# A change to a kernel

A Trainium2 kernel in Tile. Each change is traced through the code before it is run; then its result is given, and at the end why.

## The inputs

From the reference program:

~~~python
D_MODEL = 1024
BATCH = 1
SEQ = 256
DEPTH = 2
HEAD_DIM = 64
EPS = 1e-6
SWA_Q_HEADS = 8
SWA_KV_HEADS = 2
SWA_GROUP = SWA_Q_HEADS // SWA_KV_HEADS
WINDOW = 128
BLOCK = 128
SWA_WIDTH = SWA_Q_HEADS * HEAD_DIM
KV_WIDTH = SWA_KV_HEADS * HEAD_DIM
SSM_WIDTH = D_MODEL // 2
SSM_GROUP_CH = 16
SSM_GROUPS = SSM_WIDTH // SSM_GROUP_CH
SSM_STATE = 64
DT_MIN = 0.001
DT_MAX = 0.1
EVEN_IN = SWA_WIDTH + 2 * KV_WIDTH + SSM_WIDTH
EVEN_MIX = SWA_WIDTH + SSM_WIDTH
SB_HEADS = D_MODEL // HEAD_DIM
SB_WIDTH = SB_HEADS * HEAD_DIM
SB_BLOCK = 128
D_FF = -(-8 * D_MODEL // (3 * 256)) * 256
N_EVEN = (DEPTH + 1) // 2
N_ODD = DEPTH // 2
DEPTH_2 = 1
M_HEADS = 4
M_HEAD_DIM = 128
M_WIDTH = M_HEADS * M_HEAD_DIM
CONV_W = 4
CHUNK = 128
A_HEADS = 8
A_HEAD_DIM = 64
A_WIDTH = A_HEADS * A_HEAD_DIM
DIL_PATTERNS = ((128, 1), (512, 4), (2048, 16))
N_BUCKETS = 32
MAX_DISTANCE = 2048
MIX_WIDTH = M_WIDTH + A_WIDTH
IN_COLS = 3 * M_WIDTH + 2 * M_HEADS + 3 * A_WIDTH
PEER_HEADS = 8
def setup_inputs(seed=0):
    out = dict(first_inputs(seed))
    for name, value in second_inputs(seed + 1).items():
        if name != "x":
            out[name + "_2"] = value
    return out
def setup_inputs(seed=0):
    import zlib
    import numpy as np
    out = dict(_drawn_inputs(seed))
    spreads = {}
    factors = {'even_norm': 7.186,
     'q_norm': 8.0,
     'k_norm': 8.0,
     'sinks': 4.777,
     'ssm_a_re': 8.0,
     'ssm_b_re': 3.072,
     'ssm_b_im': 3.118,
     'ssm_c_re': 3.052,
     'ssm_c_im': 3.043,
     'ssm_b_glu': 8.0,
     'odd_norm': 4.078,
     'norm1_g_2': 4.67,
     'conv_b_2': 6.433,
     'ig_b_2': 200.0,
     'mh_norm_g_2': 8.0,
     'skip_m_2': 8.0,
     'qn_g_2': 8.0,
     'kn_g_2': 8.0,
     'norm2_g_2': 8.0,
     'w_query_2': 5.814,
     'sub_keys1_2': 5.986,
     'sub_keys2_2': 5.9,
     'expert_u_2': 6.449,
     'expert_v_2': 5.792}
    for name, (base, spread) in spreads.items():
        noise = np.random.default_rng([zlib.crc32(name.encode()), seed]).standard_normal(out[name].shape)
        drawn = base * np.exp(spread * noise) if base else spread * noise
        out[name] = __import__('jax').numpy.asarray(drawn.astype(out[name].dtype))
    for name, factor in factors.items():
        out[name] = (out[name] * factor).astype(out[name].dtype)
    return out
~~~

## The kernel

This version passes the check below. Parts that the changes do not touch are left out, as marked.

~~~python
import math
from contextlib import ExitStack
import numpy as np
import concourse.bass as bass
import concourse.tile as tile
from concourse import mybir
from concourse._compat import with_exitstack
F32 = mybir.dt.float32
F32R = mybir.dt.float32r
BF16 = mybir.dt.bfloat16
I32 = mybir.dt.int32
U32 = mybir.dt.uint32
AF = mybir.ActivationFunctionType
OP = mybir.AluOpType
AX = mybir.AxisListType
# ... lines 16 to 21 left out
for _n, _w in (("a_re", 16), ("a_im", 16), ("ldt", 16), ("b_re", 256), ("b_im", 256), ("c_re", 256), ("c_im", 256),
# ... lines 23 to 35 left out
for _n, _w in (("q_norm", 64), ("k_norm", 64), ("sinks", 8), ("qn", 512), ("kn", 512), ("mh", 512), ("skip", 512)):
# ... lines 37 to 40 left out
LC = 4
# ... lines 42 to 45 left out
def tile_kernel(ctx: ExitStack, tc: tile.TileContext, x, w, eu, ev, pp, cst, rows, ifb, wif, bias, wqk, subk, out, stage=99, dbg=None):
# ... lines 47 to 49 left out
    V = nc.vector
    G = nc.gpsimd
    T = nc.tensor
    S = nc.sync
    def act(o, i, f, **k):
        return A.activation(o, i, f, **k)
    def cp(o, i):
        return A.activation(o, i, AF.Copy)
    def tt(o, a, b, op, e=None):
        return (e or V).tensor_tensor(o, a, b, op=op)
    def mul(o, a, b, e=None):
        return tt(o, a, b, OP.mult, e)
    def add(o, a, b, e=None):
        return tt(o, a, b, OP.add, e)
    def sub(o, a, b, e=None):
        return tt(o, a, b, OP.subtract, e)
# ... lines 66 to 68 left out
        return (e or V).tensor_scalar(o, a, s1, s2, op0=op0, op1=op1)
    def stt(o, a, s, b, op0, op1, **k):
        return V.scalar_tensor_tensor(o, a, s, b, op0=op0, op1=op1, **k)
    consts = ctx.enter_context(tc.tile_pool(name="consts", bufs=1))
    acts = ctx.enter_context(tc.tile_pool(name="acts", bufs=1))
    ring = ctx.enter_context(tc.tile_pool(name="ring", bufs=1))
# ... lines 75 to 78 left out
    class Stream:
# ... lines 80 to 83 left out
        def prefetch(self):
            self.ahead.append(self.load())
# ... lines 86 to 88 left out
            r = self.pool.tile([128, 1024], F32, name="raw", tag="raw", bufs=self.nraw)
# ... lines 90 to 105 left out
    wk = p1.enter_context(tc.tile_pool(name="wk", bufs=1))
    xt = [wk.tile([128, 1024], F32, name=f"x{j}") for j in range(2)]
# ... lines 108 to 129 left out
    W = Stream(w, ring, 4, "w", 3)
    bfp = lambda n: bfc[:, n * 128:(n + 1) * 128]
    bfc = wk.tile([128, 384], BF16, name="bfc")
    swab = wk.tile([128, 256], BF16, name="swab")
    ones = wk.tile([128, 128], F32, name="ones")
    ifb_t = wk.tile([4, 2], F32, name="ifb_t")
    def late_consts():
# ... lines 137 to 139 left out
        for n_, k_ in ((1, "mstrict"), (2, "mincl")):
            V.tensor_copy(bfp(n_), load_c(k_, wk, tag="ctmp", bufs=1))
        V.tensor_copy(swab, load_c("swa", wk, tag="ctmp", bufs=1))
    def rsqrt(y, v, n, nm, pool=wk, e=G):
        u = pool.tile([128, n], F32, name=nm + "u", tag="rs_u%d" % n, bufs=2)
        ts(y.bitcast(I32), v.bitcast(I32), -0.5, float(0x5F3759DF), OP.mult, OP.add, e)
        for _ in range(3):
# ... lines 147 to 156 left out
    def prep(gain, acc=None):
        gi = GAINS.index(gain)
        ss = wk.tile([128, 4], F32, name="nss", tag="nss", bufs=2)
        pb = [bank() for _ in range(4)]
# ... lines 161 to 168 left out
        for k in range(8):
            p = pb[k // 2][:, (k % 2) * 256:(k % 2 + 1) * 256]
            gk = gcol[:, gi, k:k + 1]
            act(xh[:, k], p, AF.Copy, scale=gk)
        for k in range(8):
            p = pb[k // 2][:, (k % 2) * 256:(k % 2 + 1) * 256]
            stt(xl[:, k], p, gcol[:, gi, k:k + 1], xh[:, k].bitcast(F32), OP.mult, OP.subtract)
        for j in range(2):
            for hf in range(2):
                sq = wk.tile([128, 512], F32, name="nsq", tag="nsq", bufs=1)
                act(sq, xt[j][:, hf * 512:(hf + 1) * 512], AF.Square, accum_out=ss[:, 2 * j + hf:2 * j + hf + 1])
        v = wk.tile([128, 2], F32, name="nv", tag="nv", bufs=2)
        s3 = ss.rearrange("p (j h) -> p j h", h=2)
        add(v, s3[:, :, 0], s3[:, :, 1], G)
        ts(v, v, 1.0 / 1024, EPS, OP.mult, OP.add, e=G)
        r = wk.tile([128, 2], F32, name="nr", tag="nr", bufs=2)
        rsqrt(r, v, 2, "n", wk)
        return r
    last_dg = [None]
    def rows_of(r):
        dg = wk.tile([128, 2, 128], F32, name="ndg", tag="ndg", bufs=1)
        for j in range(2):
            last_dg[0] = ts(dg[:, j], ident, r[:, j:j + 1], None, OP.mult, e=G)
        p = bank()
        T.matmul(p[:, 0:256], ones, dg.rearrange("p j t -> p (j t)"), start=True, stop=True)
        rb = wk.tile([128, 256], F32, name="nrb", tag="nrb", bufs=1)
        cp(rb, p[:, 0:256])
        return rb
    def mm_ws(p, hi, lo, off, kn, rh, rl, stride=128):
        seq = ((hi, rh), (lo, rh), (hi, rl))
        for a, (l, r) in enumerate(seq):
            for k in range(kn):
                T.matmul(p, l[:, off + k * stride:off + k * stride + 128], r[:, k, :],
                         start=(a == 0 and k == 0), stop=(a == 2 and k == kn - 1))
# ... lines 203 to 206 left out
    def xs_block(n=512, tag="mm"):
        ps = [bank(tag), bank(tag)]
        per = 1024 // n
        for u in range(8 // per):
            hi, lo = W.next()
# ... lines 212 to 218 left out
    def out_accum():
        return [[bank("acc", 4) for _ in range(2)] for _ in range(2)]
    def out_chunk(acc, oh, ol, first, last):
        out_chunks(acc, [(oh, ol)], first, last)
    def out_chunks(acc, os, first, last):
        ws = [W.next() for _ in os]
# ... lines 225 to 234 left out
    def even_layer(_):
        es = ExitStack()
        sb = es.enter_context(tc.tile_pool(name="sb", bufs=1))
        at = st = sb
        ppb = st.tile([128, 1024], F32, name="ppb", tag="ppb")
        dbt = sb.tile([128, 8], F32, name="dbt")
        u4 = sb.tile([128, 16, 4, 64], F32, name="u4")
        G.memset(u4[:, :, 0:3, :], 0.0)
        bcd = [st.tile([128, 16, LC, 2, 16], F32, name="bcd%d" % i, tag="bcd%d" % i) for i in range(2)]
        for i in range(2):
            G.memset(bcd[i], 0.0)
        clr = sb.tile([128, 2, 16, LC, 2, 16], F32, name="clr")
        G.memset(clr, 0.0)
        cbd = sb.tile([128, 2, 16, 2, 16], F32, name="cbd", tag="sc", bufs=1)
        G.memset(cbd, 0.0)
# ... lines 250 to 253 left out
        def exp_f32(o, x_):
# ... lines 255 to 257 left out
            ts(r_, x_, -87.0, 87.0, OP.max, OP.min)
# ... lines 259 to 274 left out
        ts(ki, ai, 1.0 / (2 * math.pi), None, OP.mult)
        V.tensor_copy(kf, ki)
        C1, C2 = 6.28125, 0.00193500518798828125
        C3 = 2 * math.pi - C1 - C2
# ... lines 279 to 281 left out
        ts(tmp, rr, math.pi, -2 * math.pi, OP.is_gt, OP.mult)
        add(rr, rr, tmp)
        ts(tmp, rr, -math.pi, 2 * math.pi, OP.is_lt, OP.mult)
# ... lines 285 to 288 left out
        act(sh, rr, AF.Sin, scale=0.5)
        mul(sh, sh, sh)
        ts(cs, sh, -2.0, 1.0, OP.mult, OP.add)
        def cmul(orr, oii, ar_, ai_, br_, bi_, shape, e=None):
            n_ = int(np.prod(shape[1:]))
            if e is G:
                b_ = st.tile([128, 4, 512], F32, name="cmG", tag="cmG")
# ... lines 296 to 298 left out
            if len(shape) == 3:
                t = [t_.rearrange("p (s q) -> p s q", s=shape[1]) for t_ in t]
            t1, t2, t3, t4 = t
            mul(t1, ar_, br_, e)
            mul(t2, ai_, bi_, e)
            mul(t3, ar_, bi_, e)
            mul(t4, ai_, br_, e)
            sub(orr, t1, t2, e)
            add(oii, t3, t4, e)
        mul(rho, mag, mag)
        mul(rho, rho, rho)
        pr = st.tile([128, 16, LC + 1], F32, name="pr")
        pi = st.tile([128, 16, LC + 1], F32, name="pi")
        G.memset(pr[:, :, 0:1], 1.0)
        G.memset(pi[:, :, 0:1], 0.0)
        mul(pr[:, :, 1], mag, cs)
        mul(pi[:, :, 1], mag, sn)
        for n in (1, 2):
            b3 = lambda t: t[:, :, n:n + 1].to_broadcast([128, 16, n])
            cmul(pr[:, :, n + 1:2 * n + 1], pi[:, :, n + 1:2 * n + 1], pr[:, :, 1:n + 1], pi[:, :, 1:n + 1],
                 b3(pr), b3(pi), [128, 16, n])
        lm1, den, wr, wi, t0, t1 = (t16(n) for n in ("lm1", "den", "wr", "wi", "t0", "t1"))
        lre, lim = pr[:, :, 1], pi[:, :, 1]
        ts(lm1, lre, -1.0, None, OP.add)
        mul(t0, a_re, a_re)
        mul(t1, a_im, a_im)
        add(den, t0, t1)
        V.reciprocal(den, den)
        mul(t0, lm1, a_re)
        mul(t1, lim, a_im)
        add(t0, t0, t1)
        mul(wr, t0, den)
        t2, t3 = t16("t2"), t16("t3")
        mul(t2, lim, a_re)
        mul(t3, lm1, a_im)
        sub(t2, t2, t3)
        mul(wi, t2, den)
        W.prefetch()
        r = prep("even_norm")
        uP = sb.tile([128, 4, LC, 64], F32, name="uP")
        tc_ = lambda t: t.rearrange("p (c t) -> p t c", t=LC)
        pu = []
        for m in range(4):
            hi, lo = W.next()
            p = bank()
            mm_ws(p[:, :256], hi, lo, 0, 8, xh, xl)
            pu.append(p)
            if m == 0:
                continue
            if m == 1:
                rb = rows_of(r)
            for i in ((0, 1) if m == 1 else (m,)):
                mul(uP[:, i], tc_(pu[i][:, :256]), tc_(rb))
            if m == 1:
                S.dma_start(ppb, pp[:, PP["b_re"][0]:PP["c_im"][1]])
                S.dma_start(dbt, pp[:, PP["d"][0]:PP["bglu"][1]])
        dump("u", uP)
        ud = dram.tile([512, 256], F32, name="ud")
        S.dma_start(ud.rearrange("(m q) t -> q m t", m=4), uP.rearrange("q m t c -> q m (t c)"))
        uds = ud.rearrange("(s q) t -> q s t", q=32)
        for d_ in range(LC):
            (S if d_ % 2 else A).dma_start(u4[d_ * 32:(d_ + 1) * 32, :, d_:LC].rearrange("q s t c -> q s (t c)"),
                                           uds[:, :, 0:256 - 64 * d_])
        with tc.issue_after(last_dg[0].ins):
            ec = sb.tile([128, 16, 64], F32, name="ec")
            es_ = sb.tile([128, 16, 64], F32, name="es")
            zr, zi = cs, sn
            for n in range(2):
                nr, ni = t16("zr%d" % n), t16("zi%d" % n)
                cmul(nr, ni, zr, zi, zr, zi, [128, 16], G)
                zr, zi = nr, ni
            G.memset(ec[:, :, 0:1], 1.0)
            G.memset(es_[:, :, 0:1], 0.0)
            n = 1
            while n < 64:
                bz = lambda t: t[:, :, None].to_broadcast([128, 16, n])
                cmul(ec[:, :, n:2 * n], es_[:, :, n:2 * n], ec[:, :, 0:n], es_[:, :, 0:n], bz(zr), bz(zi), [128, 16, n], G)
                if n < 32:
                    nr, ni = t16("zr%d" % (10 + n)), t16("zi%d" % (10 + n))
                    cmul(nr, ni, zr, zi, zr, zi, [128, 16], G)
# ... lines 379 to 384 stand in the diff
        qn_g, kn_g, sk = row_small("q_norm"), row_small("k_norm"), row_small("sinks")
        mul(kn_g, qn_g, kn_g)
        b_re, b_im, c_re, c_im = (ppb[:, i * 256:(i + 1) * 256].rearrange("p (s q) -> p s q", s=16) for i in range(4))
        bbt = st.tile([128, 2, 16, 16], F32, name="bbt", tag="bbt")
        bbr, bbi = bbt[:, 0], bbt[:, 1]
        bc = lambda t: t[:, :, None].to_broadcast([128, 16, 16])
        cmul(bbr, bbi, bc(wr), bc(wi), b_re, b_im, [128, 16, 16])
        cneg = st.tile([128, 16, 16], F32, name="cneg")
        ts(cneg, c_im, -1.0, None, OP.mult)
        def outer(outs, j0, terms, tags, e):
            bj = lambda t: t[:, :, j0:j0 + LC, None].to_broadcast([128, 16, LC, 16])
            bm = lambda t: t[:, :, None, :].to_broadcast([128, 16, LC, 16])
            for i, (p1_, m1_, p2_, m2_, op) in enumerate(terms):
                if tags is None:
                    b_ = st.tile([128, 2, 16, LC, 16], F32, name="cmG", tag="cmG")
                    q1, q2 = b_[:, 0], b_[:, 1]
                elif tags == "wk":
                    q1, q2 = (wk.tile([128, 2, 512], F32, name="oqw", tag="nxn", bufs=2).rearrange(
                        "p a (s j q) -> p (a s) j q", j=LC, q=16) for _ in range(2))
                else:
                    q1, q2 = (st.tile([128, 16, LC, 16], F32, name="oq%d" % k, tag="oq%d" % (tags[i] + k)) for k in range(2))
                mul(q1, bj(p1_), bm(m1_), e)
                mul(q2, bj(p2_), bm(m2_), e)
                for h in range(2):
# ... lines 409 to 415 stand in the diff
            G.tensor_copy(cbd[hs, 0, :, h], c_re[hs])
            G.tensor_copy(cbd[hs, 1, :, h], cneg[hs])
        rho_t = sb.tile([128, 16, 64], F32, name="rho_t")
# ... lines 419 to 425 stand in the diff
        return nxt
    def norm_heads(rq, ssv, ssq, r, n, pool, e):
        rbc = lambda t: t[:, :, None].to_broadcast([128, 2, n // 2])
        r2 = pool.tile([128, 2], F32, name="r2")
        mul(r2, r, r, e)
        s3 = ssv.rearrange("p (a b) -> p a b", a=2)
        mul(s3, ssq, rbc(r2), e)
        ts(ssv, ssv, 1.0 / 64, EPS, OP.mult, OP.add, e)
        rsqrt(rq, ssv, n, "q", pool, e)
# ... lines 435 to 445 stand in the diff
        qT = sb.tile([128, 4, 256], F32, name="qT", tag="qT")
        kT = sb.tile([128, 256], F32, name="kT")
        at = [{}, {}]
# ... lines 449 to 460 stand in the diff
            kn = sb.tile([128, 2, 64], F32, name="kn", tag="kn", bufs=2)
            mul(kn, H8(kvp[j][:, 0:128]), rq3[:, j, 8:10, None].to_broadcast([128, 2, 64]))
            mul(kn, kn, kn_g[:, None, :].to_broadcast([128, 2, 64]))
            at[j].update(qn=qn, kn=kn)
        def heads_T(j):
            js = slice(j * 128, (j + 1) * 128)
            qn, kn = at[j]["qn"], at[j]["kn"]
            p = transpose4([qn[:, 2 * i:2 * i + 2].rearrange("p a b -> p (a b)") for i in range(4)], "acc")
            act(qT[:, :, js], p.rearrange("p (c t) -> p c t", c=4), AF.Copy, scale=0.125)
            p = bank("acc")
            T.transpose(p[:, :128], kn.rearrange("p a b -> p (a b)"), ident)
            cp(kT[:, js], p[:, :128])
        def scores(j, b):
            n = 128 * (j + 1)
            js = slice(j * 128, (j + 1) * 128)
            per = 4 // (j + 1)
            pb = [bank("acc") for _ in range(2)]
            for a_ in range(2):
                rr = slice(a_ * 64, (a_ + 1) * 64)
                for i in range(per):
                    o = pb[a_][:, i * n:(i + 1) * n]
                    T.matmul(o, qT[rr, per * b + i, js], kT[rr, :n], start=i == 0, stop=False, skip_group_check=True)
                    T.matmul(o, bfp(0), swab[:, 256 - n:], start=False, stop=True, skip_group_check=True)
            at[j]["pb%d" % b] = pb
        def smax(j, b):
            n, per, pb = 128 * (j + 1), 4 // (j + 1), at[j]["pb%d" % b]
# ... lines 487 to 493 stand in the diff
                V.tensor_reduce(mx[:, a_::2], pb[a_][:, 0:per * n].rearrange("p (i s) -> p i s", i=per), axis=AX.X, op=OP.max)
            stt(nm, mx, -1.0, nsk[:, hs], OP.mult, OP.min)
            add(e8, sk[:, hs], nm)
        def exps(j, b):
            n, per, pb = 128 * (j + 1), 4 // (j + 1), at[j]["pb%d" % b]
            for a_ in range(2):
                for i in range(per):
                    h = 2 * (per * b + i) + a_
                    act(at[j]["sc"][:, h, :n], pb[a_][:, i * n:(i + 1) * n], AF.Exp, bias=at[j]["nm"][:, h:h + 1],
                        accum_out=at[j]["den"][:, h:h + 1])
            if b == j:
                act(at[j]["e8"], at[j]["e8"], AF.Exp)
        def recip(j):
            den, e8 = at[j]["den"], at[j]["e8"]
            add(den, den, e8)
# ... lines 509 to 517 stand in the diff
                p = transpose4([at[j]["sc"][:, 4 * q + k, i * 128:(i + 1) * 128] for k in range(4)], "acc")
                cp(pt[:, 4 * q:4 * q + 4], p.rearrange("p (h t) -> p h t", h=4))
            at[j]["pt%d" % i] = pt
        def values(j, i):
            if i == 0:
                at[j]["po"] = bank("acc")
            for a_ in range(2):
                T.matmul(at[j]["po"][a_ * 64:(a_ + 1) * 64].rearrange("p (c t) -> p c t", c=4), v_t[:, i, a_, :],
                         at[j]["pt%d" % i][:, a_::2, :], start=i == 0, stop=i == j)
        def out_split(j):
            js = slice(j * 128, (j + 1) * 128)
            split(oh[:, :, js], ol[:, :, js], at[j]["po"].rearrange("p (c t) -> p c t", c=4))
        bct = [[sb.tile([128, 8, 128], F32, name="bct%d%d" % (i, q), tag="oq%d" % (2 * i + q)) for q in range(2)]
               for i in range(2)]
        def inputs_T(q):
            for i in range(2):
                p = transpose4([bcd[i][:, 4 * q + k].rearrange("p j h q -> p (j h q)") for k in range(4)])
                cp(bct[i][q // 2][:, 4 * (q % 2):4 * (q % 2) + 4, :], p.rearrange("p (s n) -> p s n", s=4))
        sp = [None, None]
        def states(half):
            sp[half] = [bank(), bank()]
            for s8 in range(8):
                for i in range(2):
                    T.matmul(sp[half][i][:, s8 * 64:(s8 + 1) * 64], bct[i][half][:, s8], u4[:, half * 8 + s8, LC - 1],
                             start=True, stop=True)
        kt = sb.tile([128, 16, 32], F32, name="kt", tag="bbt")
        tk = [None]
        def taps():
            p = bank()
            for m in range(4):
                for i in range(2):
                    for q in range(4):
                        T.matmul(p[q * 32:(q + 1) * 32, m * 128:(m + 1) * 128],
                                 cbd[:, i, 4 * m + q].rearrange("p h q -> p (h q)"),
                                 bcd[i][:, 4 * m + q].rearrange("p j h q -> p (j h q)"), start=i == 0, stop=i == 1,
                                 skip_group_check=True)
            tk[0] = sb.tile([128, 4, 128], F32, name="tk", tag="oatt", bufs=2)
            cp(tk[0], p.rearrange("p (m n) -> p m n", m=4))
        def taps_T():
            p = transpose4([tk[0][:, m] for m in range(4)])
            cp(kt, p.rearrange("p (s n) -> p s n", s=16))
        f2 = lambda t: t.rearrange("p s c -> p (s c)")
        hms = [None, None]
        def scan_ops(half):
            sr = slice(half * 8, half * 8 + 8)
# ... lines 563 to 570 stand in the diff
                lambda: mul(g1, s0, ecf),
                lambda: mul(g2, s1, esf),
                lambda: mul(g3, s1, ecf),
                lambda: mul(g4, s0, esf),
                lambda: add(g1, g1, g2),
                lambda: sub(g3, g3, g4),
                lambda: V.tensor_tensor_scan(g2, rhf, g1, 0.0, op0=OP.mult, op1=OP.add),
                lambda: V.tensor_tensor_scan(g4, rhf, g3, 0.0, op0=OP.mult, op1=OP.add),
                lambda: V.memset(hm[:, :, :, 0:1], 0.0),
                lambda: mul(g1, g2, ecf),
                lambda: mul(g3, g4, esf),
                lambda: tt(hm[:, 0, :, 1:64], v8(g1), v8(g3), OP.subtract),
                lambda: mul(g1, g2, esf),
                lambda: mul(g3, g4, ecf),
                lambda: tt(hm[:, 1, :, 1:64], v8(g1), v8(g3), OP.add),
            ]
        def run(ops):
            for f in ops:
                f()
        yb = [None, None]
        def own(mp):
            yb[mp] = bank()
            for m in (2 * mp, 2 * mp + 1):
                for q in range(4):
                    T.matmul(yb[mp][q * 32:(q + 1) * 32, (m % 2) * 256:(m % 2 + 1) * 256], kt[:, 4 * m + q],
                             u4[:, 4 * m + q].rearrange("p t c -> p (t c)"), start=m % 2 == 0, stop=False, skip_group_check=True)
        def carried(mp):
            y4 = yb[mp].rearrange("p (m t c) -> p m t c", m=2, t=LC)
            for m in range(2):
                for t_ in range(LC):
                    for i in range(2):
                        for q in range(4):
                            T.matmul(y4[q * 32:(q + 1) * 32, m, t_],
                                     clr[:, i, mp * 8 + m * 4 + q, t_].rearrange("p h q -> p (h q)"), hms[mp][:, i, m * 4 + q],
                                     start=False, stop=i == 1 and t_ == LC - 1, skip_group_check=True)
        def skip(mp):
            for m in range(2 * mp, 2 * mp + 2):
                stt(yT[:, m], uP[:, m].rearrange("p t c -> p (t c)"), dbt[:, m:m + 1], yb[mp][:, (m % 2) * 256:(m % 2 + 1) * 256],
                    OP.mult, OP.add)
        def gelu(mp):
            m2 = slice(mp * 2, mp * 2 + 2)
            act(yg[:, m2], yT[:, m2], AF.Gelu_apprx_tanh)
            split(yh[:, m2], yl[:, m2], yg[:, m2])
# ... lines 614 to 661 stand in the diff
        yT = sb.tile([128, 4, 256], F32, name="yT", tag="qT")
# ... lines 663 to 669 stand in the diff
        skip(1)
        gelu(1)
        acc = out_accum()
        out_chunk(acc, oh[:, 0], ol[:, 0], True, False)
        W.prefetch()
        out_chunk(acc, oh[:, 1], ol[:, 1], False, False)
        W.prefetch()
        out_chunk(acc, oh[:, 2], ol[:, 2], False, False)
        W.prefetch()
        out_chunk(acc, oh[:, 3], ol[:, 3], False, False)
        os_ = sb.tile([128, 4, 256], F32, name="os", tag="oq0")
        soh = sb.tile([128, 4, 256], F32R, name="soh", tag="oq1")
        sol = sb.tile([128, 4, 256], F32R, name="sol", tag="oq2")
        sg4 = sb.tile([128, 4, 256], F32, name="sg", tag="oq3")
        for m in range(4):
            if m % 2 == 0:
                hi, lo = W.next()
                W.prefetch()
            p = bank()
            mm_ws(p[:, :256], hi, lo, (m % 2) * 512, 4, yh, yl)
            sg = sg4[:, m]
            act(sg, p[:, :256], AF.Sigmoid, bias=dbt[:, 4 + m:5 + m])
            mul(os_[:, m].rearrange("p (c t) -> p t c", t=LC), yg[:, m].rearrange("p (t c) -> p t c", t=LC),
                sg.rearrange("p (t c) -> p t c", t=LC))
            split(soh[:, m], sol[:, m], os_[:, m])
        dump("os", os_)
        out_chunk(acc, soh[:, 0], sol[:, 0], False, False)
        out_chunks(acc, [(soh[:, k], sol[:, k]) for k in range(1, 4)], False, True)
        return acc
    def attn_out(sb, j, sc, v_t, kvof, rd, oh, ol, tag):
        po = bank(tag, 4)
        for i in range(j + 1):
            pt = wk.tile([128, 8, 128], F32, name="pt", tag="nxn", bufs=2)
            for q in range(2):
                p = transpose4([sc[:, 4 * q + k, i * 128:(i + 1) * 128] for k in range(4)], tag)
                cp(pt[:, 4 * q:4 * q + 4], p.rearrange("p (h t) -> p h t", h=4))
            for h in range(8):
                T.matmul(po[:, h * 64:(h + 1) * 64], pt[:, h], v_t[:, i, kvof(h), :], start=(i == 0 and h == 0),
                         stop=(i == j), skip_group_check=True)
        o = sb.tile([128, 8, 64], F32, name="oatt", tag="oatt", bufs=2)
        mul(o, po.rearrange("p (h d) -> p h d", d=64), rd[:, :, None].to_broadcast([128, 8, 64]))
        p = transpose4([o[:, 2 * i:2 * i + 2].rearrange("p a b -> p (a b)") for i in range(4)], tag)
        split(oh[:, :, j * 128:(j + 1) * 128], ol[:, :, j * 128:(j + 1) * 128], p.rearrange("p (c t) -> p c t", c=4))
    def dil_attention(sb, qT, kT, v_t, oh, ol, bias_t, mult_t):
        for j in range(2):
            n = 128 * (j + 1)
            sc = sb.tile([128, 8, 256], F32, name="sc", tag="sc", bufs=1)
            for i in range(4):
                for a in range(2):
                    p = bank("acc", 4)
                    r = slice(a * 64, (a + 1) * 64)
                    T.matmul(p[:, :n], qT[r, i, j * 128:(j + 1) * 128], kT[r, i, :n], start=True, stop=True)
                    stt(sc[:, 2 * i + a, :n], p[:, :n], 0.125, bias_t[:, 2 * i + a, 256 - n:], OP.mult, OP.add)
            nm = sb.tile([128, 8], F32, name="nm", tag="nm", bufs=2)
            V.tensor_reduce(nm, sc[:, :, :n], axis=AX.X, op=OP.max, negate=True)
            den = sb.tile([128, 8], F32, name="den8", tag="den8", bufs=2)
            for h in range(8):
                act(sc[:, h, :n], sc[:, h, :n], AF.Exp, bias=nm[:, h:h + 1])
            mul(sc[:, :, :n], sc[:, :, :n], mult_t[:, None, 256 - n:].to_broadcast([128, 8, n]))
            V.tensor_reduce(den, sc[:, :, :n], axis=AX.X, op=OP.add)
            rd = sb.tile([128, 8], F32, name="rd", tag="rd", bufs=2)
            V.reciprocal(rd, den)
            attn_out(sb, j, sc, v_t, lambda h: h, rd, oh, ol, "acc")
    last_act = [None]
    def use_set(name):
        with tc.issue_after(last_act[0].ins):
            A.preload_act_table_set(name)
    def ffn(r, gain):
        es = ExitStack()
        sb = es.enter_context(tc.tile_pool(name="ff", bufs=1))
        acc = out_accum()
        pend = []
        for f in range(22):
            gh, gl = W.next()
            pg = bank()
            mm_ws(pg[:, :256], gh, gl, 0, 8, xh, xl)
            uh, ul = W.next()
            pu = bank()
            mm_ws(pu[:, :256], uh, ul, 0, 8, xh, xl)
            if f == 0:
                rb = rows_of(r)
            g_ = sb.tile([128, 256], F32, name="fg", tag="fg", bufs=2)
            mul(g_, pg[:, :256], rb)
# ... lines 753 to 755 left out
            last_act[0] = act(sg, g_, AF.Silu)
# ... lines 757 to 765 left out
        W.prefetch()
# ... lines 767 to 769 left out
    def odd_layer(r):
        es = ExitStack()
        sb = es.enter_context(tc.tile_pool(name="sbk", bufs=1))
        use_set("natural_log_exp_and_others")
        negtri, negone = load_c("negtri", sb), load_c("negone", sb)
        v_t = sb.tile([128, 2, 1024], F32, name="ov")
        for blk in range(2):
            ps = xs_block(512)
            for j in range(2):
                act(v_t[:, j, blk * 512:(blk + 1) * 512], ps[j], AF.Copy, scale=r[:, j:j + 1])
        rb = rows_of(r)
        acc = out_accum()
        pend = None
        for c in range(9):
            if c < 8:
                hi, lo = W.next()
# ... lines 786 to 789 left out
                hi, lo = W.next()
                p = bank()
                mm_ws(p[:, :256], hi, lo, 0, 8, xh, xl)
                qT = sb.tile([128, 256], F32, name="oqT", tag="oqT", bufs=2)
                stt(qT, p[:, :256], 0.125, rb, OP.mult, OP.mult)
                ws = []
                for a in range(2):
                    r = slice(a * 64, (a + 1) * 64)
                    z = bank()
                    T.matmul(z[:, 0:256], kT[r, 0:128], qT[r, 0:256], start=True, stop=False, skip_group_check=True)
                    T.matmul(z[:, 256:384], kT[r, 128:256], qT[r, 128:256], start=False, stop=False, skip_group_check=True)
# ... lines 801 to 803 left out
                    act(e, e, AF.Exp, scale=-1.0)
# ... lines 805 to 807 left out
                    for o_ in (0, 256):
                        G.affine_select(spl[:, o_:o_ + 128], spl[:, o_:o_ + 128], pattern=[[1, 128]], compare_op=OP.is_gt,
# ... lines 810 to 818 left out
            if pend is not None:
                cc = c - 1
                po = bank()
                for a in range(2):
                    hc = slice((2 * cc + a) * 64, (2 * cc + a + 1) * 64)
                    o_ = po[a * 64:(a + 1) * 64]
                    T.matmul(o_[:, 0:256], v_t[:, 0, hc], pend[a][:, 0:256], start=True, stop=False, skip_group_check=True)
                    T.matmul(o_[:, 128:256], v_t[:, 1, hc], pend[a][:, 256:384], start=False, stop=True, skip_group_check=True)
# ... lines 827 to 831 left out
        W.prefetch()
# ... lines 833 to 835 left out
    def norm2():
        r = prep("norm2")
        rb = rows_of(r)
        for k in range(8):
            f = wk.tile([128, 256], F32, name="n2", tag="nxn", bufs=2)
# ... lines 841 to 843 left out
    def mix2(r):
        es = ExitStack()
        sb = es.enter_context(tc.tile_pool(name="m2", bufs=1))
# ... lines 847 to 855 left out
        for m in range(4):
            hi, lo = W.next()
# ... lines 858 to 880 left out
        mul(nat, pif[:, 0:16].rearrange("p (j e) -> p j e", j=2), r[:, :, None].to_broadcast([128, 2, 8]))
# ... lines 882 to 891 left out
        act(ab, ab, AF.Exp, scale=-1.0)
        act(ab, ab, AF.Ln, bias=1.0)
        stt(ls, fg, 0.0, ab, OP.min, OP.subtract)
        V.tensor_tensor_scan(bcum, reset, ls, 0.0, op0=OP.mult, op1=OP.add)
# ... lines 896 to 908 left out
        act(em, em, AF.Exp, scale=-1.0)
        act(iw, rM[:, 128:256], AF.Exp, scale=-1.0, bias=m1)
# ... lines 911 to 916 left out
        qT = sb.tile([128, 4, 256], F32, name="mqT")
# ... lines 918 to 920 left out
        for h in range(4):
# ... lines 922 to 924 left out
            cp(qT[:, h], p[:, 0:256])
            act(kT[:, h], p[:, 256:512], AF.Copy, scale=ks)
# ... lines 927 to 929 left out
        act(k0, p.rearrange("p (h d) -> p h d", h=4), AF.Copy, scale=ks)
        mul(k0, k0, col[:, 5, :, None].to_broadcast([128, 4, 128]))
        das = ExitStack()
        da = das.enter_context(tc.tile_pool(name="da", bufs=1))
        bias_t = da.tile([128, 8, 256], F32, name="bias_t")
        S.dma_start(bias_t, bias)
        qn_g, kn_g = (row_b(n, da, S) for n in ("qn", "kn"))
        gqk = qn_g
        mul(gqk, qn_g, kn_g)
        qp = xs_block(512, "acc")
        kp = xs_block(512, "acc")
        ssq = da.tile([128, 2, 16], F32, name="ssq2")
        for j in range(2):
            sq = da.tile([128, 16, 64], F32, name="sq2", tag="sq2", bufs=1)
            act(sq[:, 0:8], qp[j].rearrange("p (h d) -> p h d", d=64), AF.Square)
            act(sq[:, 8:16], kp[j].rearrange("p (h d) -> p h d", d=64), AF.Square)
            V.tensor_reduce(ssq[:, j], sq, axis=AX.X, op=OP.add)
        rq = da.tile([128, 32], F32, name="rq2")
        ssv = da.tile([128, 32], F32, name="ssv2")
        rq3 = norm_heads(rq, ssv, ssq, r, 32, da, V)
        aqT = da.tile([128, 4, 256], F32, name="aqT")
        akT = da.tile([128, 4, 256], F32, name="akT")
        for j in range(2):
            for which, ps, dst in ((0, qp, aqT), (1, kp, akT)):
                qn = da.tile([128, 8, 64], F32, name="qn2", tag="qn2", bufs=2)
                mul(qn, ps[j].rearrange("p (h d) -> p h d", d=64),
                    rq3[:, j, which * 8:which * 8 + 8, None].to_broadcast([128, 8, 64]))
# ... lines 957 to 962 left out
        for j in range(2):
            act(av[:, j], ps[j].rearrange("p (h d) -> p h d", d=64), AF.Copy, scale=r[:, j:j + 1])
# ... lines 965 to 970 left out
        for j in range(2):
            act(vE[:, j, :, 0:128], ps[j].rearrange("p (h d) -> p h d", h=4), AF.Copy, scale=r[:, j:j + 1])
        sz = sb.tile([128, 2, 512], F32, name="sz")
        ps = xs_block(512)
        for j in range(2):
            act(sz[:, j], ps[j], AF.Sigmoid, scale=r[:, j:j + 1])
# ... lines 977 to 989 left out
        for c in range(2):
# ... lines 991 to 1000 left out
            for h in range(4):
                T.matmul(p[:, h * 128:(h + 1) * 128], kT[:, h, t0], qT[:, h, t0], start=True, stop=True)
            mul(D, D, p.rearrange("p (h t) -> p h t", h=4))
            ht = sm.tile([128, 4, 129], F32, name="ht", tag="ht", bufs=2)
            for hp in range(2):
# ... lines 1006 to 1012 left out
                else:
                    pi_ = bank()
                    for a in range(2):
                        h = 2 * hp + a
                        T.matmul(pi_[:, a * 129:(a + 1) * 129], qT[:, h, t0], cst1[:, h], start=True, stop=True)
                    mul(ht[:, 2 * hp:2 * hp + 2], pi_[:, 0:258].rearrange("p (h d) -> p h d", h=2),
                        col[:, 4, 2 * hp:2 * hp + 2, None].to_broadcast([128, 2, 129]))
# ... lines 1020 to 1025 left out
            mul(hn, ht[:, :, 0:128], dn[:, :, None].to_broadcast([128, 4, 128]))
            hsq = sm.tile([128, 4, 128], F32, name="hsq", tag="hsq", bufs=1)
            act(hsq, hn, AF.Square)
            V.tensor_reduce(ssm_[:, c], hsq, axis=AX.X, op=OP.add)
# ... lines 1030 to 1034 left out
        for c in range(2):
# ... lines 1036 to 1038 left out
            mul(hn, hn, hr[:, c * 4:(c + 1) * 4, None].to_broadcast([128, 4, 128]))
# ... lines 1040 to 1049 left out
        acc = out_accum()
# ... lines 1051 to 1066 left out
    if only == 5:
        W.i = 216
        steps = []
    elif only is not None:
        W.i = W_START[only]
# ... lines 1072 to 1093 left out
    p2 = ctx.enter_context(tc.tile_pool(name="p2", bufs=1))
# ... lines 1095 to 1104 left out
    V.tensor_copy(iota4, iota[:, :, None].to_broadcast([128, 128, 4]))
    tv = p2.tile([128, 2, 16, 16], F32, name="tv", tag="gb", bufs=2)
    ti = p2.tile([128, 2, 16, 16], U32, name="ti", tag="gb", bufs=2)
    def q_step(m):
        hi, lo = W.next()
        p = bank()
        mm_ws(p[:, :256], hi, lo, 0, 8, xh, xl)
        qT = p2.tile([128, 256], F32, name="pqT", tag="cand", bufs=2)
        cp(qT, p[:, :256])
        p = bank()
        for j in range(2):
            T.matmul(p[:, j * 128:(j + 1) * 128], qT[:, j * 128:(j + 1) * 128], subk_t[:, m], start=True, stop=True)
        sc = scs[:, m * 256:(m + 1) * 256].rearrange("p (j k) -> p j k", j=2)
        cp(sc, p[:, 0:256].rearrange("p (j k) -> p j k", j=2))
        if "s" in dbg:
            for j in range(2):
                S.dma_start(dbg["s"][j * 128:(j + 1) * 128, m], sc[:, j])
# ... lines 1122 to 1137 left out
    def top_b(j, h):
        v, vc, ic = tv[:, j], st_j[j]["vc"], st_j[j]["ic"]
        cand = p2.tile([128, 16, 16], F32, name="cand", tag="cand", bufs=2)
        add(cand, v[:, 2 * h, :, None].to_broadcast([128, 16, 16]), v[:, 2 * h + 1, None, :].to_broadcast([128, 16, 16]))
        top16(vc[:, h], ic[:, h], cand.rearrange("p a b -> p (a b)"))
    def top_c(j):
        vc, ic = st_j[j]["vc"], st_j[j]["ic"]
        gt = p2.tile([128, 8, 16], F32, name="gt", tag="gt", bufs=1)
        sub(gt, vc, vc[:, :, 0:1].to_broadcast([128, 8, 16]))
        act(gt, gt, AF.Exp)
        gs = p2.tile([128, 8], F32, name="gsum", tag="gsum", bufs=1)
        V.tensor_reduce(gs, gt, axis=AX.X, op=OP.add)
        V.reciprocal(gs, gs)
        mul(gt, gt, gs[:, :, None].to_broadcast([128, 8, 16]))
# ... lines 1152 to 1163 left out
    def top_d(j, i, h):
        d_ = st_j[j]
        oh = p2.tile([128, 16, 16], F32, name="toh", tag="cand", bufs=2)
        tt(oh, d_["qf"][i][:, h, :, None].to_broadcast([128, 16, 16]), iota[:, None, 0:16].to_broadcast([128, 16, 16]), OP.is_equal)
        mul(oh, oh, d_["iF"][:, 2 * h + i, None, :].to_broadcast([128, 16, 16]))
        V.tensor_reduce(d_["e12"][:, i, h], oh, axis=AX.X, op=OP.add)
# ... lines 1170 to 1188 left out
    def gate_step(b, t0, pool):
# ... lines 1190 to 1192 left out
        def tb(i, n):
            return pkT[:, i, t0:t0 + 8].rearrange("p (g t) -> p g t", g=2)[:, :, None, :].to_broadcast([128, 2, n, 4])
        def ib(c, n):
            return iota4[:, c:c + n, :][:, None].to_broadcast([128, 2, n, 4])
# ... lines 1197 to 1241 left out
    acc = out_accum()
# ... lines 1243 to 1301 left out
    I = {k: np.asarray(v) for k, v in I.items()}
# ... lines 1303 to 1384 left out
~~~

## The check

Each version is built for the chip and then run in the instruction-level simulator with its race detector on. The run must end, and the outputs must be finite and agree with the reference within bounds. A version can fail by a data race, a semaphore race, a deadlock, NaN or inf, wrong values, a read of memory that it has not written, or a refusal by the build. The simulator fills memory that was never written with NaN and refuses most reads of bytes that still belong to an earlier tile. Tile gives a tile its slot at its first write; tiles of one tag take their slots in the order in which the code first writes them, while other ready work may be reordered; a deadlock over slots is found when the kernel is built.

## Change 1, to the kernel above

~~~diff
--- before.py
+++ after.py
@@ -379,6 +379,11 @@
                     zr, zi = nr, ni
                 n *= 2
         qp = xs_block(512, "acc")
+        ssq = sb.tile([128, 2, 10], F32, name="ssq")
+        sq = sb.tile([128, 2, 8, 64], F32, name="sq", tag="qT")
+        for j in range(2):
+            act(sq[:, j], qp[j].rearrange("p (h d) -> p h d", d=64), AF.Square)
+            V.tensor_reduce(ssq[:, j, 0:8], sq[:, j], axis=AX.X, op=OP.add)
         kvp = xs_block(256, "acc")
         late_consts()
         row_small = lambda n: row_b(n, sb, S)
@@ -409,7 +414,7 @@
                     hs = slice(h * 64, (h + 1) * 64)
                     tt(outs[i][hs, :, :, h, :], q1[hs], q2[hs], op, e)
         outer(bcd, 0, ((pr, bbr, pi, bbi, OP.subtract), (pr, bbi, pi, bbr, OP.add)), (0, 2), V)
-        clr1 = lambda: outer([clr[:, 1]], 1, ((pr, cneg, pi, c_re, OP.subtract),), "wk", V)
+        clr1 = lambda: outer([clr[:, 1]], 1, ((pr, cneg, pi, c_re, OP.subtract),), None, G)
         clr0 = lambda: outer([clr[:, 0]], 1, ((pr, c_re, pi, cneg, OP.add),), None, G)
         for h in range(2):
             hs = slice(h * 64, (h + 1) * 64)
@@ -419,7 +424,7 @@
         cp(rho_t, rho[:, :, None].to_broadcast([128, 16, 64]))
         G.memset(rho_t[:, :, 0:1], 0.0)
         with tc.manual_schedule(engines={mybir.EngineType.PE, mybir.EngineType.DVE, mybir.EngineType.Activation, mybir.EngineType.Pool}):
-            acc = even_core(sb, r, qp, kvp, kn_g, sk, bcd, cbd, clr, clr0, clr1, u4, uP, ec, es_, rho_t, dbt)
+            acc = even_core(sb, r, qp, kvp, ssq, kn_g, sk, bcd, cbd, clr, clr0, clr1, u4, uP, ec, es_, rho_t, dbt)
         W.prefetch()
         nxt = prep("ffn0", acc)
         es.close()
@@ -435,11 +440,10 @@
         rq3 = rq.rearrange("p (a b) -> p a b", a=2)
         mul(rq3, rq3, rbc(r), e)
         return rq3
-    def even_core(sb, r, qp, kvp, kn_g, sk, bcd, cbd, clr, clr0, clr1, u4, uP, ec, es_, rho_t, dbt):
+    def even_core(sb, r, qp, kvp, ssq, kn_g, sk, bcd, cbd, clr, clr0, clr1, u4, uP, ec, es_, rho_t, dbt):
         H8 = lambda t: t.rearrange("p (h d) -> p h d", d=64)
         oh = sb.tile([128, 4, 256], F32R, name="oh")
         ol = sb.tile([128, 4, 256], F32R, name="ol")
-        ssq = sb.tile([128, 2, 10], F32, name="ssq")
         v_t = sb.tile([128, 2, 2, 64], F32, name="v_t")
         rq = sb.tile([128, 20], F32, name="rq")
         ssv = sb.tile([128, 20], F32, name="ssv")
@@ -449,12 +453,14 @@
         nsk = sb.tile([128, 8], F32, name="nsk")
         wu = sb.tile([128, 8], F32, name="wu")
         ts(nsk, sk, -1.0, None, OP.mult, None, G)
-        def squares(j):
-            sq = sb.tile([128, 10, 64], F32, name="sq", tag="qT")
-            act(sq[:, 0:8], H8(qp[j]), AF.Square)
-            act(sq[:, 8:10], H8(kvp[j][:, 0:128]), AF.Square)
-            act(v_t[:, j], H8(kvp[j][:, 128:256]), AF.Copy, scale=r[:, j:j + 1])
-            V.tensor_reduce(ssq[:, j], sq, axis=AX.X, op=OP.add)
+        def values_in():
+            for j in range(2):
+                act(v_t[:, j], H8(kvp[j][:, 128:256]), AF.Copy, scale=r[:, j:j + 1])
+        def squares_k():
+            for j in range(2):
+                sk_ = sb.tile([128, 2, 64], F32, name="sk_", tag="kn", bufs=2)
+                act(sk_, H8(kvp[j][:, 0:128]), AF.Square)
+                V.tensor_reduce(ssq[:, j, 8:10], sk_, axis=AX.X, op=OP.add)
         def heads(j, rq3):
             qn = sb.tile([128, 8, 64], F32, name="qn", tag="oatt", bufs=2)
             mul(qn, H8(qp[j]), rq3[:, j, 0:8, None].to_broadcast([128, 8, 64]))
@@ -487,7 +493,7 @@
             if b == 0:
                 for k, w_ in (("mx", 8), ("nm", 8), ("e8", 8), ("den", 8)):
                     at[j][k] = sb.tile([128, w_], F32, name=k, tag=k + "8", bufs=2)
-                at[j]["sc"] = sb.tile([128, 8, 256], F32, name="sc", tag="sc", bufs=1)
+                at[j]["sc"] = sb.tile([128, 8, n], F32, name="sc", tag=("oq3", "sc")[j])
             hs = slice(2 * per * b, 2 * per * (b + 1))
             mx, nm, e8 = (at[j][k][:, hs] for k in ("mx", "nm", "e8"))
             for a_ in range(2):
@@ -509,9 +515,10 @@
             rd = sb.tile([128, 8], F32, name="rd", tag="rd", bufs=2)
             V.reciprocal(rd, den)
             at[j]["rd"] = rd
-        def scaled(j, i):
-            x_ = at[j]["sc"][:, :, i * 128:(i + 1) * 128]
-            mul(x_, x_, at[j]["rd"][:, :, None].to_broadcast([128, 8, 128]))
+        def scaled(j):
+            n = 128 * (j + 1)
+            for h in range(8):
+                act(at[j]["sc"][:, h, :n], at[j]["sc"][:, h, :n], AF.Copy, scale=at[j]["rd"][:, h:h + 1])
         def probs_T(j, i):
             pt = sb.tile([128, 8, 128], F32, name="pt", tag="oq%d" % (2 + i))
             for q in range(2):
@@ -563,8 +570,12 @@
             ecf, esf, rhf = f2(ec[:, sr]), f2(es_[:, sr]), f2(rho_t[:, sr])
             hm = sb.tile([128, 2, 8, 64], F32, name="hm", tag="oq%d" % half)
             hms[half] = hm
-            g_ = [wk.tile([128, 2, 512], F32, name="g", tag="nxn", bufs=2) for _ in range(2)]
-            g1, g2, g3, g4 = g_[0][:, 0], g_[0][:, 1], g_[1][:, 0], g_[1][:, 1]
+            if half == 0:
+                g_ = [wk.tile([128, 2, 512], F32, name="g", tag="nxn", bufs=2) for _ in range(2)]
+                g1, g2, g3, g4 = g_[0][:, 0], g_[0][:, 1], g_[1][:, 0], g_[1][:, 1]
+            else:
+                g_ = sb.tile([128, 4, 512], F32, name="g", tag="cmG")
+                g1, g2, g3, g4 = (g_[:, k] for k in range(4))
             v8 = lambda t: t.rearrange("p (s c) -> p s c", s=8)[:, :, 0:63]
             s0, s1 = sp[half]
             return [
@@ -614,48 +625,51 @@
         W.prefetch()
         for q in range(4):
             inputs_T(q)
+        squares_k()
+        rq3 = norm_heads(rq, ssv, ssq, r, 20, sb, V)
+        taps()
+        clr0()
         clr1()
-        squares(0)
-        squares(1)
-        rq3 = norm_heads(rq, ssv, ssq, r, 20, sb, G)
-        clr0()
+        values_in()
         states(0)
-        states(1)
-        r0 = scan_ops(0)
-        run(r0[:6])
         heads(0, rq3)
         heads(1, rq3)
         heads_T(0)
-        taps()
         heads_T(1)
         act(wu, sk, AF.Exp)
+        r0 = scan_ops(0)
+        run(r0[:6])
         scores(0, 0)
+        smax(0, 0)
+        states(1)
+        run(r0[6:8])
         scores(1, 0)
+        exps(0, 0)
         taps_T()
-        run(r0[6:8])
-        smax(0, 0)
-        exps(0, 0)
-        own(0)
+        W.prefetch()
+        smax(1, 0)
+        exps(1, 0)
         run(r0[8:])
         recip(0)
-        scaled(0, 0)
-        smax(1, 0)
-        probs_T(0, 0)
-        exps(1, 0)
-        values(0, 0)
+        scaled(0)
+        own(0)
         scores(1, 1)
         smax(1, 1)
+        probs_T(0, 0)
+        values(0, 0)
         exps(1, 1)
+        recip(1)
+        r1 = scan_ops(1)
+        run(r1[:4])
+        scaled(1)
+        W.prefetch()
         out_split(0)
+        run(r1[4:8])
         carried(0)
-        r1 = scan_ops(1)
-        run(r1[:8])
-        recip(1)
-        scaled(1, 0)
+        own(1)
         probs_T(1, 0)
-        scaled(1, 1)
+        probs_T(1, 1)
         values(1, 0)
-        probs_T(1, 1)
         values(1, 1)
         run(r1[8:])
         out_split(1)
@@ -663,7 +677,6 @@
         yg = sb.tile([128, 4, 256], F32, name="yg", tag="bcd0")
         yhl = sb.tile([128, 2, 4, 256], F32R, name="yhl", tag="bcd1")
         yh, yl = yhl[:, 0], yhl[:, 1]
-        own(1)
         carried(1)
         skip(0)
         gelu(0)
~~~

### Trace

1. The diff, hunk by hunk.
- Pre-core: `ssq` moves out of the core; `sq` `[128,2,8,64]` takes tag "qT"; ACT squares read `qp[j]` (PSUM tag "acc") and a VectorE reduce reads `sq[:, j]`.
- `clr1`: tag "wk" on V becomes None on G, so tag "cmG".
- The call and signature of `even_core` carry `ssq`.
- `squares` becomes `values_in` and `squares_k`, the latter with `sk_` on tag "kn", bufs=2.
- `smax`: `sc` gets width `n`, tag "oq3" for j=0 and "sc" for j=1.
- `scaled(j)` becomes eight ACT copies with a per-partition scale.
- `scan_ops(1)`: `g_` moves from `wk` "nxn" to `sb` "cmG".
- The main order changes: `norm_heads` on V, `taps()` early, two more `W.prefetch()`, `own(1)` earlier.

2. `ssq` and `sq`. The first trip, j=0, writes `ssq[:,0,0:8]`, and j=1 writes `ssq[:,1,0:8]`. `squares_k` writes columns 8:10 for both j. `norm_heads` then reads all 20 values by `mul(s3, ssq, rbc(r2), e)`. No column stays unwritten. Tag "qT" holds 1024 floats = 4096 bytes for `sq`, `qT` and `yT` alike. `sq` is last read by its reduce, ahead of `qT`'s first write in `heads_T(0)`, and `yT` is first written in `skip(0)`, after every `scores`. Closed.

3. `clr1` on G. Operands `pr`, `cneg`, `pi`, `c_re` and output `clr[:,1]` are SBUF tiles, so the PSUM ban on GpSimd is not touched. The tile `[128,2,16,4,16]` is 2048 floats, 8192 bytes, the size of `cmul`'s `[128,4,512]`. `clr0` then `clr1` each take the single "cmG" slot on G, in order. Next comes `g_` `[128,4,512]`, first written by `r1[0]` on V, after `clr1` in the code. Could G wait for V behind that? `clr0` and `clr1` need only values made before the core, so no cycle forms. `carried(0)` reads `clr` after both. `g_[:,k]` is `[128,512]`, the shape of the old halves.

4. `norm_heads(..., V)`: `rsqrt` takes `e`, and `mix2` already passes V with n=32; all operands are SBUF tiles, legal for VectorE. `r` and `ssq` are written before the core.

5. Tag "kn", two slots: `sk_0`, `sk_1`, `kn_0`, `kn_1`. Each `sk_` is freed by its own reduce in `squares_k`, and all are `[128,2,64]`. Closed.

6. Tag "oatt", two slots. Formerly `qn_0`, `qn_1`, then `tk`. Now `tk` is written in `taps()`, then `qn_0` in `heads(0)`, then `qn_1` in `heads(1)`, while `tk` lives until `taps_T()`, after `heads_T(1)`. Does `qn_1` find a slot? `tk` cannot be the one freed: `taps_T` stands behind `heads_T(1)` on PE, which reads `qn_1`. `qn_0` is freed by the four transposes of `heads_T(0)`. On PE those stand behind `inputs_T`, `taps` and `states(0)`, none of which needs `qn_1`. Their bank is an "acc" slot, and `qp[0]` is finished after `mul(qn, H8(qp[j]), ...)` of j=0. So V stalls at `qn_1`, PE transposes `qn_0`, and V goes on. This holds where slots come from a free pool; a strict rotation would hand `qn_1` the slot of `tk` and close a cycle. Tile's scheduler allocates from a free pool, so the order can be met. This is the tightest spot so far.

7. The second bank of `heads_T(0)`, for `kT`: `kvp[0]` is freed after `squares_k`, `values_in` and `kn_0`, all before `heads(1)`; even if `qp[1]`'s slot were wanted, `qn_0` is already transposed by then. No cycle.

8. Tags "oq0" to "oq3". Every tile is 1024 floats.
- oq3: `bct[1][1]` is read by `states(1)`; `sc` of j=0 `[128,8,128]` is only named in `smax(0,0)` and first written in `exps(0,0)`, after `states(1)`. It is last read by `probs_T(0,0)`, and `pt` of (1,1) follows, then `sg4`.
- oq2: `bct[1][0]` is read by `states(0)`; then `pt` (0,0), read by `values(0,0)`; then `pt` (1,0).
- oq0: `bct[0][0]`, then `hm` of half 0, first written at `r0[8]`. oq1: `bct[0][1]`, read by `states(1)`, then `hm` of half 1 in `r1[8:]`.
All close in code order.

9. Tag "sc": `cbd` is read by `taps()`, now early; `sc` of j=1 is first written in `exps(1,0)`. Tag "bbt": `bbr`/`bbi` are last read in `outer(bcd, ...)`, before `kt`.

10. Indices of `sc`. For j=0, n=128: `exps` writes `[:, h, :128]`, `scaled(0)` the same span, and `probs_T(0,0)` reads 0:128. For j=1, n=256: `exps(1,0)` writes heads 0 to 3, `exps(1,1)` heads 4 to 7, then `recip(1)` and `scaled(1)` cover 256 columns, and `probs_T` reads i=0 and 1. Scaling comes once per element in both. The ScalarE scale may be a `[128,1]` pointer, and `rd[:, h:h+1]` is that. `rd` has bufs=2, one per j.

11. PSUM "acc", four banks. `heads_T` uses four in turn, each freed by its copy. `scores(0,0)` takes two, `scores(1,0)` two. `scores(1,1)` needs two from j=0, freed by `exps(0,0)`, which is earlier. `probs_T(0,0)` takes two, freed by `exps(1,0)`. `values(0,0)` finds a bank freed by the `pt` copies; if it had to wait for a `scores(1,1)` bank, `exps(1,1)` needs nothing from `values`. After `out_split(0)`, `probs_T(1,0)`, `probs_T(1,1)` and `values(1,0)` have room.

12. PSUM "mm": `prep` holds four banks at once, so at least four exist. `states(0)` two, freed by `r0[:4]`; `states(1)` two; `taps_T` one, brief; `own(0)` one. `own(1)` comes after `r1[:4]`, which frees `sp[1]`. At most four are live.

13. Accumulation in `yb`: `own(mp)` starts with m even and is followed by `carried(mp)`, in that PE order for mp=0 and 1. `own(1)` has its own bank, so it does not clear bits of `yb[0]`. `kt` is written by `taps_T`, ahead of `own(0)`.

14. `W.prefetch()`. The count ahead was 1, and becomes 3. `out_chunk` 0 takes one (2), prefetch 3, then 2, 3, 2, 3, 2. The gate loop gives 1, 2, 1, 2; the next `out_chunk` 1; `out_chunks` takes three. Peak is 3 ahead, and each refill between the `out_chunk` calls stands after the matmuls of the chunk it replaces. `Stream(w, ring, 4, "w", 3)` holds numbers 4 and 3; the class body is left out, but either as a depth admits 3 ahead at those points. The order of weights is unchanged.

15. Cross-engine cycles. ACT: `exps(0,0)`, `kt` copy, `exps(1,0)`, `scaled(0)`, `pt` copies, `exps(1,1)`, `scaled(1)`. V: `smax(0,0)`, `smax(1,0)`, `r0[8:]`, `recip(0)`, `smax(1,1)`, `recip(1)`, `r1[:4]`. PE: `scores(1,0)`, `taps_T`, `own(0)`, `scores(1,1)`, `probs_T(0,0)`. `scaled(0)` waits for `recip(0)`, which waits for `exps(0,0)`; `smax(1,1)` waits for `scores(1,1)`, which waits for nothing later. No loop.

16. Weighing. No unwritten byte, illegal operand or changed value turned up. The riskiest new access is `qn_1`'s first write on "oatt" while `tk` is live; the transposes of `qn_0` in `heads_T(0)` free a slot without needing `qn_1`. A slot deadlock there is the remaining doubt. The forecast is that the version passes.

Verdict before the run: it passes the check (chance of passing: 80 in 100).

### Result

The version passed the check.

## Why change 1 passed

A near version deadlocked:

~~~text
DeadlockException: Deadlock detected!
Tile sc_1013 (needed by I-1018, InstActivation from kernel.py::55) is waiting for a slot of tag 'sc' (without tag= or offset=, a tile's tag is its name) of pool 'sb' (bufs=1); all of that tag's slots are held by sc_953.
Tile raw_1377 (needed by I-1378, InstDMACopy from kernel.py::90) is waiting for a slot of tag 'raw' (without tag= or offset=, a tile's tag is its name) of pool 'ring' (bufs=4); all of that tag's slots are held by raw_1101, raw_1319, raw_1337, raw_1355.
If the tiles on a line above must be live at the same time, raise bufs= for their tag or give some of them another tag.
  line 1394, in kernel: with tile.TileContext(nc) as tc:
~~~

From that version to this one:

~~~diff
--- before.py
+++ after.py
@@ -494,5 +494,5 @@
                 for k, w_ in (("mx", 8), ("nm", 8), ("e8", 8), ("den", 8)):
                     at[j][k] = sb.tile([128, w_], F32, name=k, tag=k + "8", bufs=2)
-                at[j]["sc"] = sb.tile([128, 8, 256], F32, name="sc", tag="sc", bufs=1)
+                at[j]["sc"] = sb.tile([128, 8, n], F32, name="sc", tag=("oq3", "sc")[j])
             hs = slice(2 * per * b, 2 * per * (b + 1))
             mx, nm, e8 = (at[j][k][:, hs] for k in ("mx", "nm", "e8"))
~~~

The easiest place to break is the pair of `sc` tiles. ACT is inside `tc.manual_schedule`, and the new order puts `exps(1, 0)` ahead of `scaled(0)`. The j=1 tile is therefore first written while the j=0 tile still has `scaled(0)` and `probs_T(0, 0)` to come.

In the near version both tiles used `tag="sc", bufs=1`. Its message shows sc_1013, needed by an `InstActivation` issued through `act`, waiting for the one slot held by sc_953. That matches the first `AF.Exp` write of `exps(1, 0)`. The slot could be freed only after `scaled(0)`, which stands behind that write on ACT, and after the transposes of `probs_T(0, 0)` on PE, which wait for `scaled(0)`. The raw_1377 line is likely downstream: later weight loads pile up behind the stall.

`tag=("oq3", "sc")[j]` separates the two. In "oq3", `bct[1][1]` is last read by `states(1)`, before `exps(0, 0)`. The next tile there, `pt` of `probs_T(1, 1)`, comes after `probs_T(0, 0)` has read the j=0 `sc`. Width `n` makes that tile 8*128*4 = 4096 bytes, the size of its neighbours. In "sc" only `cbd` comes first, and `taps()` reads it early.

The deciding rule comes from the message and Tile's slot rule: a tile waits at its first write until a slot of its tag is free.

On a chip. No chip run of this version is shown, and a pass in the simulator leaves that open.

The trace in hindsight. One statement is false: step 4 says that `ssq` is written before the core, but its columns 8:10 are written by `squares_k()` inside `even_core`, as step 2 says. That call stands before `norm_heads`, so no read comes early. Steps 8 and 9 decided it: they put the j=0 `sc` in "oq3" and the j=1 `sc` in "sc", and closed each tag in code order. They did not say that `exps(1, 0)` stands before `scaled(0)` on ACT, which makes two slots necessary; step 15 listed that order but looked only at data waits. Step 16 instead named `qn_1` on "oatt" as the riskiest write. Step 6 rested on slots coming from a free pool rather than strict rotation, and step 14 on the left-out body of `Stream`. The pass settles both doubts for this build: neither "oatt" nor the extra prefetches deadlock. The message also confirms bufs=4 for "raw".

To carry over. When a reordering under a manual schedule moves one block's first write ahead of the previous block's last reads on the same engine, check that the two tiles do not share a one-slot tag, and that any borrowed tag's earlier and later tiles fit around the new lifetime.
